# A change to a kernel

A Trainium2 kernel in raw Bass. Each change is traced through the code before it is run; then its result is given, and at the end why.

## The inputs

From the reference program:

~~~python
D_MODEL = 1024
BATCH = 1
SEQ = 1024
DEPTH = 1
CTX_LEN = 256
GRID_W = 64
N_MIXERS = 3
ALPHA = (2 * DEPTH) ** 0.25
BETA = (8 * DEPTH) ** -0.25
LN_EPS = 1e-6
RMS_EPS = 1e-6
N_MOD = 6
FFN_HIDDEN = -(-8 * D_MODEL // (3 * 256)) * 256
POOL_WINDOWS = (2, 4, 8, 16)
N_POOL_GROUPS = len(POOL_WINDOWS)
POOL_GROUP_DIM = D_MODEL // N_POOL_GROUPS
HGRN_HEAD_DIM = 128
HGRN_HEADS = D_MODEL // HGRN_HEAD_DIM
HGRN_CHUNK = 64
NA_HEAD_DIM = 64
NA_HEADS = D_MODEL // NA_HEAD_DIM
NA_ROWS = 8
NA_COLS = 16
NA_QBLOCK = 16
NA_KBAND = 32
N_POOL_LAYERS = len(range(0, DEPTH, N_MIXERS))
N_HGRN_LAYERS = len(range(1, DEPTH, N_MIXERS))
N_NA_LAYERS = len(range(2, DEPTH, N_MIXERS))
DEPTH_2 = 2
EPS = 1e-6
DA_HEADS = 8
DA_QK_DIM = 64
DA_V_DIM = 2 * DA_QK_DIM
DA_WIDTH = DA_HEADS * DA_V_DIM
Q_BLOCK = 128
ML_HEADS = 4
ML_QK_DIM = 128
ML_V_DIM = 256
ML_WIDTH = ML_HEADS * ML_V_DIM
ML_CHUNK = 128
CONV_WIDTH = 4
SG_GROUPS = 8
SG_CHUNK = 128
SG_WIDTH = 2 * D_MODEL
def setup_inputs(seed=0):
    out = dict(first_inputs(seed))
    for name, value in second_inputs(seed + 1).items():
        if name != "x":
            out[name + "_2"] = value
    return out
def setup_inputs(seed=0):
    import zlib
    import numpy as np
    out = dict(_drawn_inputs(seed))
    spreads = {}
    factors = {'pool_scale': 8.0,
     'l0_b_igate_2': 64.0,
     'l0_conv_b_2': 4.337,
     'l0_lambda_k2_2': 7.049,
     'l1_sg_norm_g_2': 3.525}
    for name, (base, spread) in spreads.items():
        noise = np.random.default_rng([zlib.crc32(name.encode()), seed]).standard_normal(out[name].shape)
        drawn = base * np.exp(spread * noise) if base else spread * noise
        out[name] = __import__('jax').numpy.asarray(drawn.astype(out[name].dtype))
    for name, factor in factors.items():
        out[name] = (out[name] * factor).astype(out[name].dtype)
    return out
~~~

## The kernel

This version passes the check below. Parts that the changes do not touch are left out, as marked.

~~~python
import math
from contextlib import ExitStack
import numpy as np
import concourse.bass as bass
from concourse import mybir
F32 = mybir.dt.float32
F32R = mybir.dt.float32r
BF16 = mybir.dt.bfloat16
ALU = mybir.AluOpType
ACT = mybir.ActivationFunctionType
AX_X = mybir.AxisListType.X
P = 128
T = 1024
HALF = 512
# ... lines 15 to 91 left out
def turn_event(i, part):
    return i if i < 4 else 4 + 2 * (i - 4) + part
# ... lines 94 to 105 left out
    def __init__(self, sem, per=1, prime=0, first=0, base=0):
        self.sem, self.per, self.prime, self.first, self.base = sem, per, prime, first, base
    def at(self, turn, event=None):
        event = self.per - 1 if event is None else event
        return (turn - self.first) * self.per + (self.base + self.prime * self.per + event + 1)
def build(nc, x_t, params, mod_w, pool_w, w_in, w_c, edges, w_spatial, b_spatial, out):
    with ExitStack() as ctx:
# ... lines 113 to 130 left out
        h_hi = fixed("h_hi", [P, KT, T], F32R)
# ... lines 132 to 210 left out
        (t2_hi, _), (t2_lo, o_t2l) = (take(f"t2_{n}", [P, KT // 2, HALF], F32R) for n in ("hi", "lo"))
# ... lines 212 to 251 left out
        (mq_hi, o_q), (mq_lo, _) = (take(f"ml_{n}", [P, T], F32R) for n in ("qh", "ql"))
        (mi_hi, o_i), (mi_lo, _) = (take(f"ml_{n}", [P, T], F32R) for n in ("ih", "il"))
        (mk_hi, o_k), (mk_lo, _) = (take(f"ml_{n}", [P, T], F32R) for n in ("kh", "kl"))
        (kw_hi, o_w), (kw_lo, _) = (take(f"ml_{n}", [P, NC, P], F32R) for n in ("wh", "wl"))
        (va_hi, o_v), (va_lo, _) = (take(f"ml_{n}", [P, NC, VA], F32R) for n in ("vh", "vl"))
# ... lines 257 to 303 left out
        ps = ctx.enter_context(nc.psum_tensor("ps", [P, 4 * T], F32))
        PS = [ps[:, n * T:(n + 1) * T] for n in range(4)]
# ... lines 306 to 324 left out
        def after(earlier, total, per=1):
# ... lines 326 to 362 left out
        a_qh, a_ql, a_kh, a_kl, a_v, a_z = (beat(f"a_{n}", 2) for n in ("qh", "ql", "kh", "kl", "v", "z"))
        a_vtr, a_vh, a_vl = beat("a_vtr", 2), beat("a_vh", 2), beat("a_vl", 2)
        a_score, a_max, a_exp = beat("a_score", 16), beat("a_max", 16), beat("a_exp", 16)
        a_rec, a_nr, a_p0, a_mix = beat("a_rec", 8), beat("a_nr", 8), beat("a_p0", 8), beat("a_mix", 8)
        a_tr, a_hi_d, a_lo_d = beat("a_tr", 12), beat("a_hi_d", 12), beat("a_lo_d", 12)
# ... lines 368 to 398 left out
        def _(sp):
# ... lines 400 to 550 left out
        def _(pool):
# ... lines 552 to 585 left out
            def split_low(use, ns=range(1, 2 * KT, 2)):
                for n in ns:
                    e, k = divmod(n, KT)
                    pool.wait_ge(s_hi.sem, s_hi.at(use, n))
                    pool.tensor_tensor(h_lo[:, k, half_of(e)], input_tile(use, n), h_hi[:, k, half_of(e)].bitcast(F32),
# ... lines 591 to 768 left out
                pool.tensor_tensor(gu_s2[:], gu_s1[:], gate_source(A11), ALU.subtract).then_inc(u_sum.sem, 1)
                pool.wait_ge(u_sum.sem, u_sum.at(f, 2))
                pool.tensor_tensor(gu_s4[:], gate_source(A12), gu_s2[:], ALU.subtract).then_inc(u_sum.sem, 1)
            def gate_low(f, j):
                pool.wait_ge(u_hi.sem, u_hi.at(f, GATE_ORDER.index(j)))
                low, high = (gate_ring(tile, last, j).rearrange("p k f -> p (k f)") for tile, last in ((all_lo, u_lo6), (all_hi, u_hi6)))
                pool.tensor_tensor(low, gate_source(j), high.bitcast(F32), ALU.subtract).then_inc(u_lo.sem, 1)
            def values_low(d):
                hi, lo = (tile[:].rearrange("p k f -> p (k f)") for tile in turned_values(d))
                pool.wait_ge(c_hi_done.sem, c_hi_done.at(TC_SG + d))
                pool.tensor_tensor(lo, raw[C][:], hi.bitcast(F32), ALU.subtract).then_inc(c_split.sem, 1)
            def slab_low(q, n):
                b, s = divmod(n, 2)
                pool.wait_ge(o_hi.sem, o_hi.at(q, n))
                pool.tensor_tensor(wlo[s][:, 4 * b:4 * b + 4, :].rearrange("p k f -> p (k f)"), raw[s][:, half_of(b)],
                                   whi[s][:, 4 * b:4 * b + 4, :].rearrange("p k f -> p (k f)").bitcast(F32), ALU.subtract)\
                    .then_inc(o_lo.sem, 1)
            def y_low(d):
                hi, lo = sy[d // 2 % 2][d % 2]
                pool.wait_ge(e_yh.sem, e_yh.at(d))
                pool.tensor_tensor(lo[:], uz[d % 2][:], hi[:].bitcast(F32), ALU.subtract).then_inc(e_yl.sem, 1)
            def spatial_low(g):
                pool.wait_ge(w_h.sem, w_h.at(g))
                pool.tensor_tensor(wr_lo[:], wr[:], wr_hi[:].bitcast(F32), ALU.subtract).then_inc(w_l.sem, 1)
            pool.wait_ge(v_sq.sem, v_sq.at(NC * SV_SETS - 1))
            pool.wait_ge(v_st[0].sem, v_st[0].at(SV_SETS // 2 - 1))
            gate_sums(0)
            for j in GATE_ORDER:
                gate_low(0, j)
            gate_sums(1)
            for j in GATE_ORDER:
                gate_low(1, j)
            values_low(0)
            gate_sums(2)
            for j in GATE_ORDER:
                gate_low(2, j)
            spatial_low(0)
            with pool.Fori(3, LAST_GATE) as f:
                gate_sums(f)
                for j in GATE_ORDER:
                    gate_low(f, j)
            gate_sums(LAST_GATE)
            for j in GATE_ORDER:
                gate_low(LAST_GATE, j)
            values_low(1)
            for n in range(4):
                slab_low(0, n)
            y_low(0)
            y_low(1)
            spatial_low(1)
            values_low(2)
            for q in range(SG_PAIRS):
                last = q == SG_PAIRS - 1
                if q > 0:
                    slab_low(q, 2)
                    slab_low(q, 3)
                values_low(2 * q + 3)
                y_low(2 * q + 2)
                if last:
                    split_c(TC_SG + SG_TILES)
                else:
                    slab_low(q + 1, 0)
                    slab_low(q + 1, 1)
                    values_low(2 * q + 4)
                y_low(2 * q + 3)
                if not last:
                    spatial_low(q + 2)
            pool.wait_ge(o_mm.sem, o_mm.at(SG_PAIRS - 1))
            split_in(T_SG, 0, T_SG // 2 + SG_TILES + SG_PAIRS)
            pool.wait_ge(refill.sem, refill.at(1))
            residual(1, range(LAST_ON_POOL))
        @block.tensor
        def _(pe):
            pe.sem_inc(in_mm.sem, in_mm.prime)
            pe.sem_inc(c_mm.sem, c_mm.prime)
            def three(dst, w_h, w_l, r_h, r_l, first, last):
                pe.matmul(dst, w_h, r_h, start=first, stop=False, skip_group_check=True)
                pe.matmul(dst, w_h, r_l, start=False, stop=False, skip_group_check=True)
                return pe.matmul(dst, w_l, r_h, start=False, stop=last, skip_group_check=True)
            def keep_running(dst, slot, n):
                for _ in range(n):
                    pe.matmul(dst, whi[slot][:, 0, :], whi[slot][:, 0:4, :].rearrange("p k f -> p (k f)"), start=True, stop=True,
                              skip_group_check=True)
            def project(n, slot, stream=in_split, done=in_mm, bank=None, between=None):
                dst = PS[slot if bank is None else bank]
                pe.wait_ge(stream.sem, stream.at(n))
                for t0 in (0, HALF):
                    if t0 and between is not None:
                        between()
                    for k in range(KT):
                        mm = three(dst[:, t0:t0 + HALF], whi[slot][:, k, :], wlo[slot][:, k, :],
                                   h_hi[:, k, t0:t0 + HALF], h_lo[:, k, t0:t0 + HALF], k == 0, k == KT - 1)
                mm.then_inc(done.sem, 1)
            def project_first(use, slabs, between):
                for slot, split, value, _, _ in slabs:
                    pe.wait_ge(split.sem, value)
                if use == 1:
                    keep_running(PS[slabs[0][3]][:, 0:HALF], slabs[0][0], 6)
                for e in range(2):
                    cols = half_of(e)
                    for k in range(KT):
                        n = e * KT + k
                        pe.wait_ge(s_lo[n % 2].sem, s_lo[n % 2].at(use, n // 2))
                        for slot, _, _, bank, done in slabs:
                            mm = three(PS[bank][:, cols], whi[slot][:, k, :], wlo[slot][:, k, :],
                                       h_hi[:, k, cols], h_lo[:, k, cols], k == 0, k == KT - 1)
                            if k == KT - 1 and done[e] is not None:
                                mm.then_inc(done[e].sem, 1)
                        if e == 0:
                            between(k)
            def project_quarter(n, slot, part):
                t0 = part // 2 * HALF
                if part == 0:
                    pe.wait_ge(in_split.sem, in_split.at(n))
                for k in range(part % 2 * (KT // 2), (part % 2 + 1) * (KT // 2)):
                    mm = three(PS[slot][:, t0:t0 + HALF], whi[slot][:, k, :], wlo[slot][:, k, :],
                               h_hi[:, k, t0:t0 + HALF], h_lo[:, k, t0:t0 + HALF], k == 0, k == KT - 1)
                if part == 3:
                    mm.then_inc(in_mm.sem, 1)
            def out_half(slot, d, e, dst, r_h, r_l, done, n):
                cols = slice(e * HALF, (e + 1) * HALF)
                mm = three(dst[:, cols], whi[slot][:, d, :], wlo[slot][:, d, :], r_h[:, cols], r_l[:, cols], True, True)
                mm.then_inc((done if d == KT - 1 and n == 1 else out_mm).sem, 1)
            def project_out(n, o, r_h, r_l, slot=C, split=c_split, done=c_mm):
                pe.wait_ge(split.sem, split.at(n))
                for d in range(KT):
                    for e in range(2):
                        if d >= 2:
                            pe.wait_ge(out_ev.sem, out_ev.at(o, 2 * (d - 2) + e))
                        else:
                            pe.wait_ge(out_ev.sem, out_ev.at(o - 1, 2 * (KT - 2 + d) + e))
                        out_half(slot, d, e, PS[2 + d % 2], r_h, r_l, done, e)
            def project_out_in(n, o, r_h, r_l, slot):
                project_out(n, o, r_h, r_l, slot, in_split, in_mm)
            def sum_part(bank, weights, k, tile, opens=True):
                for g in range(4):
                    mm = pe.matmul(bank[32 * g:32 * g + 32, :], weights, tile[:, g * P:(g + 1) * P],
                                   start=(opens and k == 0), stop=(k == KT - 1), skip_group_check=True)
                return mm
            def stat_part(norm, e, k, tile, opens=True):
                return sum_part(stat_bank[norm][e], ones[:, 0:32], k, tile, opens)
            def weighted_parts(e, k):
                n = e * KT + k
                columns = [tile[:, k:k + 1].to_broadcast([P, 32]) for tile in (gain_sq, gain_shift)]
                pe.wait_ge(n_cent.sem, n_cent.at(1, n))
                sum_part(cross_bank[e], columns[1], k, resid[:, k, half_of(e)])
                pe.wait_ge(n_sq.sem, n_sq.at(1, n))
                sum_part(gain_bank[e], columns[0], k, sq[n % 4][:], opens=False)
                stat_part(1, e, k, sq[n % 4][:], opens=False).then_inc(n_ssum.sem, 1)
            def mean_part(norm, e, k):
                mm = stat_part(norm, e, k, resid[:, k, half_of(e)])
                if k == KT - 1:
                    mm.then_inc(n_mean_mm.sem, 1)
            def square_part(norm, e, k):
                place = square_place(norm, e * KT + k)
                pe.wait_ge(n_sq.sem, n_sq.at(square_turn(norm), place))
                stat_part(norm, e, k, sq[place % 4][:]).then_inc(n_ssum.sem, 1)
            def spread(norm, e, tile):
                for g in range(4):
                    mm = pe.matmul(wide_bank[norm][e][:, g * P:(g + 1) * P], ident[:, 32 * g:32 * g + 1].to_broadcast([P, P]), tile[:],
                                   start=True, stop=True, skip_group_check=True)
                return mm
            def spread_mean(norm, e):
                pe.wait_ge(n_mean.sem, n_mean.at(norm, e))
                spread(norm, e, mean_q[e]).then_inc(n_mean_wide.sem, 1)
            def spread_rstd(norm, e):
# ... lines 935 to 962 left out
            def mod_block(n):
# ... lines 964 to 966 left out
                for k in range(KT):
                    row = k % 4 * 32
                    mm = pe.matmul(mod_bank[row:row + 1, :], silu_c[:, k:k + 1],
                                   mod_big[n % MOD_BUFFERS][:, k, :], start=(k < 4), stop=(k >= 4), skip_group_check=True)
                mm.then_inc(mod_mm.sem, 1)
            def mod_columns(n):
                pe.wait_ge(mod_out.sem, mod_out.at(n))
                for j in range(HALF // P):
                    col = MOD_ORDER[n] * (HALF // P) + j
                    mm = pe.matmul(mod_cols[n // 2][:, col:col + 1], mod_row[n % 2][:, j * P:(j + 1) * P], ones[:, 0:1],
                                   start=True, stop=True, skip_group_check=True)
                mm.then_inc(mod_turn.sem, 1)
            def pool_tile(j):
# ... lines 980 to 984 left out
                for t0 in (0, HALF):
                    for k in range(2):
                        mm = pe.matmul(pool_bank[e][:, t0:t0 + HALF], pw[:, g, k, e * P:(e + 1) * P],
                                       acc[:, 2 * g + k, t0:t0 + HALF], start=(k == 0), stop=(k == 1),
                                       skip_group_check=True)
# ... lines 990 to 1042 left out
            FFN_INPUT = {A11: (h_hi[:, low_k, 0:HALF], h_lo[:, low_k, 0:HALF]), A12: (h_hi[:, high_k, 0:HALF], h_lo[:, high_k, 0:HALF]),
                         S4: (h_hi[:, high_k, HALF:T], h_lo[:, high_k, HALF:T]), A22: (h_hi[:, low_k, HALF:T], h_lo[:, low_k, HALF:T]),
# ... lines 1045 to 1058 left out
            def ffn_regular():
                for i, (j, rows, e, bank) in enumerate(FIRST_PRODUCTS):
                    pe.wait_ge(r_lo.sem, r_lo.at(1, block_event(1, j)))
                    w_h, w_l = ring(all_hi, 1, 0, j), ring(all_lo, 1, 0, j)
                    for k in range(KT // 2):
                        row = rows * (KT // 2) + k
                        mm = three(BANK[bank], w_h[:, k, :], w_l[:, k, :], h_hi[:, row, half_of(e)], h_lo[:, row, half_of(e)],
# ... lines 1066 to 1124 left out
                if d < 2:
                    for k in range(4 * d, 4 * d + 4):
                        pe.wait_ge(out_ev.sem, out_ev.at(F_TILES - 2, KT + k))
                        mean_part(1, 0, k)
                if d == 3:
                    spread_mean(1, 0)
                if d >= 3:
                    pe.wait_ge(out_ev.sem, out_ev.at(F_TILES - 1, 2 * (d - 3) + 1))
                    mean_part(1, 1, d - 3)
                if d >= 4:
                    weighted_parts(0, d - 4)
            out_pass(F_TILES - 2, 1, 2 * KT, slabs, True, ffn_means, last=True)
            for k in range(5, KT):
                pe.wait_ge(out_ev.sem, out_ev.at(F_TILES - 1, 2 * k + 1))
                mean_part(1, 1, k)
            for k in range(4, 6):
                weighted_parts(0, k)
            spread_mean(1, 1)
            for k in range(6, KT):
                weighted_parts(0, k)
            spread_rstd(1, 0)
            for k in range(3):
                weighted_parts(1, k)
            spread_rstd(2, 0)
            def second_sums(k):
                for n in range(3 + 2 * k, min(5 + 2 * k, KT)):
                    weighted_parts(1, n)
                if k == 4:
                    spread_rstd(1, 1)
                if k == 6:
                    spread_rstd(2, 1)
            project_first(1, [(C, c_split, c_split.at(C_GATES), 0, (None, c_mm)),
                              (0, in_split, in_split.at(IN_DA), 3, (in_half, in_mm))], second_sums)
            score_bank = (PS[0], PS[1])
            turn_bank = PS[2][:, 0:HALF]
            value_bank = PS[2][:, HALF:T]
            def da_half(h, s, e, ks=range(KT)):
                slot, t0 = s % 2, e * HALF
                if e == 0 and ks[0] == 0:
                    pe.wait_ge(in_split.sem, in_split.at(4 * h + (IN_DA + s)))
                for k in ks:
                    mm = three(PS[3][:, t0:t0 + HALF], whi[slot][:, k, :], wlo[slot][:, k, :],
                               h_hi[:, k, t0:t0 + HALF], h_lo[:, k, t0:t0 + HALF], k == 0, k == KT - 1)
                if ks[-1] == KT - 1:
                    mm.then_inc((in_half, in_mm)[e].sem, 1)
            def da_out_half(h, d, n):
                e = da_halves(d)[n]
                if d == 0 and n == 0:
                    pe.wait_ge(c_split.sem, c_split.at(C_DA + h))
                if d == 0:
                    pe.wait_ge(a_yl.sem, a_yl.at(h, e))
                if d >= 1:
                    pe.wait_ge(out_ev.sem, out_ev.at(OUT_DA + h, 2 * (d - 1) + da_halves(d - 1).index(e)))
                out_half(C, d, e, PS[3], y_hi, y_lo, c_mm, n)
            def da_scores(h, i):
                if i == 0:
                    pe.wait_ge(a_kl.sem, a_kl.at(h, 0))
                if i == HALF // P:
                    pe.wait_ge(a_kl.sem, a_kl.at(h, 1))
                    pe.wait_ge(a_vl.sem, a_vl.at(h))
                cols = slice(i * P, (i + 1) * P)
                if i >= 1:
                    pe.wait_ge(a_exp.sem, a_exp.at(h, 2 * (i - 1)))
                    pe.wait_ge(a_mix.sem, a_mix.at(h, i - 1))
                for c in range(2):
                    pe.matmul(score_bank[c][:, cols], ident_b[:], mask_b[:], start=True, stop=False, skip_group_check=True)
                for t0 in range(0, (i + 1) * P, HALF):
                    t1 = min(t0 + HALF, (i + 1) * P)
                    diagonal = t1 == (i + 1) * P
                    for n, (q, k) in enumerate(((q_hi, k_hi), (q_hi, k_lo), (q_lo, k_hi))):
                        for c in range(2):
                            rows = slice(c * DA_QK, (c + 1) * DA_QK)
                            mm = pe.matmul(score_bank[c][:, t0:t1], q[rows, cols], k[rows, t0:t1],
                                           start=(n == 0 and not diagonal), stop=(n == 2), skip_group_check=True)
                            if diagonal and n == 2:
                                mm.then_inc(a_score.sem, 1)
            def da_turn(h, i, part):
                pe.wait_ge(a_mix.sem, a_mix.at(h, i))
                if part == 1 or i >= 1:
                    pe.wait_ge(a_lo_d.sem, a_lo_d.at(h, turn_event(i, part) - 1))
# ... lines 1205 to 1210 stand in the diff
                    pe.wait_ge(a_vl.sem, a_vl.at(h))
                if j == 2:
                    pe.wait_ge(a_o.sem, a_o.at(h, 1))
                    pe.wait_ge(a_sq.sem, a_sq.at(h, 1))
                first_col = j % 2 * 2 * P
                for b in range(2 * j + 2):
                    both = b <= 2 * j
                    slots = slice(2 * b, 2 * b + (2 if both else 1))
                    mm = three(value_bank[:, first_col:first_col + (2 if both else 1) * P], v_hi[:, b, :], v_lo[:, b, :],
                               a_hi[:, slots, :].rearrange("p b q -> p (b q)"), a_lo[:, slots, :].rearrange("p b q -> p (b q)"),
                               b == 0, b == 2 * j + 1)
                if j % 2 == 1:
                    mm.then_inc(a_pv.sem, 1)
            def da_squares(h, last=False):
                pe.wait_ge(a_sq.sem, a_sq.at(h))
                pe.wait_ge(a_o.sem, a_o.at(h))
                if not last:
                    pe.wait_ge(a_vl.sem, a_vl.at(h + 1))
                for g in range(4):
                    mm = pe.matmul(norm_stat(last)[32 * g:32 * g + 32, :], ones[:, 0:32], da_sq[:, g * QUARTER:(g + 1) * QUARTER],
                                   start=True, stop=True, skip_group_check=True)
                mm.then_inc(a_ss.sem, 1)
            def da_spread(h, last=False):
                pe.wait_ge(a_r.sem, a_r.at(h, 2))
                for g in range(4):
                    dst = norm_wide(last, g // 2)[:, g % 2 * QUARTER:(g % 2 + 1) * QUARTER]
                    for part in (da_rq_hi, da_rq_lo):
                        mm = pe.matmul(dst, row_of[:, g:g + 1].to_broadcast([P, P]), part[:], start=(part is da_rq_hi),
                                       stop=(part is da_rq_lo), skip_group_check=True)
                mm.then_inc(a_r.sem, 1)
            def da_head(h, first=False, last=False):
                out = not first
                pe.wait_ge(a_kl.sem, a_kl.at(h, 0))
                if out:
                    pe.wait_ge(out_ev.sem, out_ev.at(OUT_DA + h - 2))
                da_half(h, DA_Z_SLAB, 0, range(0, KT // 2))
                if out:
                    da_values(h - 1, KT // 2 - 1)
                da_scores(h, 0)
                pe.wait_ge(a_v.sem, a_v.at(h))
                for e in range(2):
                    for b in range(4):
                        mm = pe.transpose(score_bank[e][:, HALF + b * P:HALF + (b + 1) * P],
                                          v_t[:, (4 * e + b) * P:(4 * e + b + 1) * P], ident[:])
                    mm.then_inc(a_vtr.sem, 1)
                da_half(h, DA_Z_SLAB, 0, range(KT // 2, KT))
                if out:
                    da_squares(h - 1)
                da_scores(h, 1)
                pe.wait_ge(a_kl.sem, a_kl.at(h, 1))
                da_half(h, DA_Z_SLAB, 1)
                da_turn(h, 0, 0)
                da_scores(h, 2)
                da_turn(h, 1, 0)
                pe.wait_ge(a_z.sem, a_z.at(h, 0))
                da_half(h + 1, DA_V_SLAB, 0)
                if out:
                    da_spread(h - 1)
                da_values(h, 0)
                da_turn(h, 2, 0)
                da_scores(h, 3)
                pe.wait_ge(a_z.sem, a_z.at(h, 1))
                da_half(h + 1, DA_V_SLAB, 1)
                da_turn(h, 3, 0)
                da_scores(h, 4)
                pe.wait_ge(a_v.sem, a_v.at(h + 1))
                if out:
                    pe.wait_ge(a_z.sem, a_z.at(h))
                    for d in DA_TILES[3]:
                        for n in range(2):
                            da_out_half(h - 1, d, n)
                for i in range(4, KT):
                    s, e = (DA_Q_SLAB, DA_K_SLAB)[(i - 4) // 2], i % 2
                    tiles = DA_TILES[i] if out else ()
                    if out:
                        da_out_half(h - 1, tiles[0], 0)
                    if last and i >= 5:
# ... lines 1288 to 1293 stand in the diff
                        da_scores(h, 7)
                        if not last:
                            if out:
                                pe.wait_ge(out_ev.sem, out_ev.at(OUT_DA + h - 1, 2 * tiles[0]))
                            da_half(h + 1, s, e)
                    if not last and i >= 5:
                        before = (a_ql, a_ql, a_kl)[i - 5]
                        pe.wait_ge(before.sem, before.at(h + 1, (0, 1, 0)[i - 5]))
                    if out:
                        da_out_half(h - 1, tiles[0], 1)
                    for d in tiles[1:]:
                        da_out_half(h - 1, d, 0)
                        if d == tiles[1] and i < 5:
                            da_turn(h, i, 0)
                        da_out_half(h - 1, d, 1)
                    if i < 6:
                        da_scores(h, i + 1)
                    if not last and i != 6:
                        if out:
                            pe.wait_ge(out_ev.sem, out_ev.at(OUT_DA + h - 1, 2 * tiles[-1]))
                        da_half(h + 1, s, e)
                    da_turn(h, i, 1)
            for n, (s, e) in enumerate((s, e) for s in (DA_Q_SLAB, DA_K_SLAB) for e in range(2)):
                read = (a_v, a_ql)[n // 2]
                pe.wait_ge(read.sem, read.at(0, e))
                da_half(0, s, e)
            pe.wait_ge(g_in.sem, 2)
            pe.wait_ge(a_row.sem, 1)
            da_head(0, first=True)
            with pe.Fori(1, DA_HEADS - 1) as h:
                da_head(h)
            da_head(DA_HEADS - 1, last=True)
            da_values(DA_HEADS - 1, KT // 2 - 1)
            project_quarter(IN_ML + 1, 1, 0)
            da_squares(DA_HEADS - 1, last=True)
            project_quarter(IN_ML + 1, 1, 1)
            da_spread(DA_HEADS - 1, last=True)
            for part in (2, 3):
                project_quarter(IN_ML + 1, 1, part)
            pe.wait_ge(a_yl.sem, a_yl.at(DA_HEADS - 1))
            project_out(C_DA + DA_HEADS - 1, OUT_DA + DA_HEADS - 1, y_hi, y_lo)
            def ml_head(h, last=False):
                n, cn = IN_ML + 8 * h + 2, C_ML + 2 * h
                def turn_keys():
                    pe.wait_ge(out_ev.sem, out_ev.at(OUT_ML + 2 * h - 1))
                    pe.wait_ge(m_silu.sem, m_silu.at(h, 1))
                    turn_tiles(PS[2], lambda b: kt[:, b * P:(b + 1) * P], m_ktr.sem)
                def turn_values(e):
                    pe.wait_ge(m_vt.sem, m_vt.at(h, e))
                    turn_tiles(PS[e], lambda b: (mt, kt)[e][:, b * P:(b + 1) * P], m_vtr.sem)
                pe.wait_ge(m_conv.sem, m_conv.at(h, 3))
                project(n, 0, between=turn_keys)
                pe.wait_ge(m_qkl.sem, m_qkl.at(h, 1))
                for c in range(NC):
                    cols = slice(c * CHUNK, (c + 1) * CHUNK)
                    mm = three(PS[3][:, cols], mk_hi[:, cols], mk_lo[:, cols], mq_hi[:, cols], mq_lo[:, cols], True, True)
                mm.then_inc(m_s.sem, 1)
                pe.wait_ge(m_conv.sem, m_conv.at(h, 7))
                project(n + 1, 1, between=lambda: turn_values(0))
                pe.wait_ge(m_vl.sem, m_vl.at(h, 3))
                project_quarter(n + 2, 0, 0)
                turn_values(1)
                project_quarter(n + 2, 0, 1)
                def state_part(c):
                    if c >= 2:
                        pe.wait_ge(m_c.sem, m_c.at(h, c - 2))
                    dst = PS[3][:, (c % 2) * HALF:(c % 2) * HALF + VA]
                    three(dst, kw_hi[:, c, :], kw_lo[:, c, :], va_hi[:, c, :], va_lo[:, c, :], True, True)\
                        .then_inc(m_p.sem, 1)
                pe.wait_ge(m_kwl.sem, m_kwl.at(h))
                pe.wait_ge(m_vl.sem, m_vl.at(h))
                pe.wait_ge(m_am.sem, m_am.at(h))
                state_part(0)
                pe.wait_ge(m_qkl.sem, m_qkl.at(h, 2))
                pe.wait_ge(m_al.sem, m_al.at(h))
                for c in range(NC):
                    if c + 1 < NC - 1:
                        state_part(c + 1)
                    if c >= 2:
                        pe.wait_ge(m_hm.sem, m_hm.at(h, c - 2))
# ... lines 1374 to 1451 left out
            def value_part(c, k, dst, w_h, w_l, first, last):
                cols = slice(c * CHUNK, (c + 1) * CHUNK)
                return three(dst, h_hi[:, k, cols], h_lo[:, k, cols], w_h, w_l, first, last)
# ... lines 1455 to 1526 left out
            def sg_spatial(d):
# ... lines 1528 to 1531 left out
                for c in range(NC):
                    pe.matmul(spatial[:, c, :, :], v_h[:, c, :], wr_both[:, :, c, :], start=True, stop=False, skip_group_check=True)
                    mm = pe.matmul(spatial[:, c, 0, :], v_l[:, c, :], wr_hi[:, c, :], start=False, stop=True, skip_group_check=True)
# ... lines 1535 to 1615 left out
        def _(act):
# ... lines 1617 to 1700 left out
            def split_high(use, n):
                e, k = divmod(n, KT)
                act.wait_ge(s_tmp.sem, s_tmp.at(use, n))
                act.activation(h_hi[:, k, half_of(e)], input_tile(use, n), ACT.Copy).then_inc(s_hi.sem, 1)
# ... lines 1705 to 1785 left out
            for k in range(KT // 2):
                turned_high(t_sum, t_sum.at(KT + k), h_hi[:, k, HALF:T], t4_raw[:, k, :])
# ... lines 1788 to 1869 left out
            turn_bank = PS[2][:, 0:HALF]
# ... lines 1871 to 1892 left out
            def da_turned(h, i, part):
                slots, blocks = turned_slots(i, part)
                act.wait_ge(a_tr.sem, a_tr.at(h, turn_event(i, part)))
                act.activation(a_hi[:, slots, :], turn_bank[:, 0:blocks * P].rearrange("p (b q) -> p b q", q=P), ACT.Copy)\
# ... lines 1897 to 2271 left out
            def fourth_high(k):
                act.wait_ge(tin_sum.sem, tin_sum.at(k))
                act.activation(h_hi[:, k, HALF:T], g4_raw[:, k, :], ACT.Copy).then_inc(tin_hi.sem, 1)
# ... lines 2275 to 2322 left out
        def _(dve):
# ... lines 2324 to 2428 left out
            def split_low(use, n):
                e, k = divmod(n, KT)
                dve.wait_ge(s_hi.sem, s_hi.at(use, n))
                dve.tensor_tensor(h_lo[:, k, half_of(e)], input_tile(use, n), h_hi[:, k, half_of(e)].bitcast(F32),
# ... lines 2433 to 2513 left out
            for k in half_k:
                turned_low(KT + k, h_lo[:, k, HALF:T], t4_raw[:, k, :], h_hi[:, k, HALF:T])
# ... lines 2516 to 2633 left out
            turn_bank = PS[2][:, 0:HALF]
# ... lines 2635 to 2665 left out
            def da_turn_low(h, i, part):
                slots, blocks = turned_slots(i, part)
                dve.wait_ge(a_hi_d.sem, a_hi_d.at(h, turn_event(i, part)))
                dve.tensor_tensor(a_lo[:, slots, :], turn_bank[:, 0:blocks * P].rearrange("p (b q) -> p b q", q=P),
                                  a_hi[:, slots, :].bitcast(F32), ALU.subtract).then_inc(a_lo_d.sem, 1)
# ... lines 2671 to 2949 left out
            def gate_inputs(k):
                (h11, l11), (h21, l21), (h12, l12), (h22, l22) = (
                    [tile[:, row, half_of(e)].bitcast(F32) for tile in (h_hi, h_lo)]
# ... lines 2953 to 2979 left out
            for k in range(KT // 2):
                dve.wait_ge(tin_hi.sem, tin_hi.at(3 * KT // 2 + k))
                dve.tensor_tensor(h_lo[:, k, HALF:T], g4_raw[:, k, :], h_hi[:, k, HALF:T].bitcast(F32), ALU.subtract).then_inc(tin_lo.sem, 1)
# ... lines 2983 to 3170 left out
~~~

## The check

Each version is built for the chip and then run in the instruction-level simulator with its race detector on. The run must end, and the outputs must be finite and agree with the reference within bounds. A version can fail by a data race, a semaphore race, a deadlock, NaN or inf, wrong values, a read of memory that it has not written, or a refusal by the build. The simulator fills memory that was never written with NaN and refuses most reads of bytes that still belong to an earlier tile.

## Change 1, to the kernel above

~~~diff
--- before.py
+++ after.py
@@ -1205,6 +1205,15 @@
                 for b in range(4 * part, min(4 * part + 4, i + 1)):
                     mm = pe.transpose(turn_bank[:, (b % 4) * P:(b % 4 + 1) * P], p_0[i % 2][:, b * P:(b + 1) * P], ident[:])
                 mm.then_inc(a_tr.sem, 1)
+            def keep_head(i):
+                if i == 4:
+                    pe.wait_ge(a_lo_d.sem, a_lo_d.at(0, turn_event(4, 0) - 1))
+                    for _ in range(8):
+                        pe.matmul(turn_bank, h_hi[:, 0, 0:P], h_hi[:, 0, 0:HALF], start=True, stop=True, skip_group_check=True)
+                else:
+                    for _ in range(14):
+                        pe.matmul(value_bank[:, 2 * P:HALF], h_hi[:, 0, 0:P], h_hi[:, 0, 0:2 * P], start=True, stop=True,
+                                  skip_group_check=True)
             def da_values(h, j):
                 pe.wait_ge(a_lo_d.sem, a_lo_d.at(h, turn_event(2 * j + 1, (2 * j + 1) // 4)))
                 if j == 0:
@@ -1288,6 +1297,8 @@
                         keep_running(PS[3][:, half_of(1 - da_halves(tiles[0])[0])], C, 12)
                     if i % 2 == 0:
                         da_values(h, i // 2 - 1)
+                    if first and i in (4, 7):
+                        keep_head(i)
                     if i >= 5 or not tiles[1:]:
                         da_turn(h, i, 0)
                     if i == 6:
~~~

### Trace

1. Hunk by hunk.
 - Hunk 1 defines `keep_head(i)` on the tensor queue. For i == 4 it waits on `a_lo_d` and issues 8 matmuls into `turn_bank` = `PS[2][:, 0:HALF]`. Otherwise it issues 14 matmuls into `value_bank[:, 2 * P:HALF]`, columns 256..511 of the other bank of `PS[2]`. Both read `h_hi[:, 0, ...]`.
 - Hunk 2 calls it in `da_head` when `first and i in (4, 7)`, after the even-i `da_values` and before `da_turn(h, i, 0)`. No semaphore is incremented.

2. Operands. `PS[2]` spans 1024 fp32, so `turn_bank` is one 2 KiB bank and `value_bank` the next. The first form has a 128x128 stationary and 512 moving columns into 512 outputs. The second has 256 moving columns into 256 outputs. Neither crosses a bank. `h_hi` is F32R with 128 partitions, the same tile that `da_half` streams. Operands are legal. Both bank names are assigned before `da_head(0, first=True)` runs.

3. Is `h_hi[:, 0, 0:512]` written, and still in place? `project_first` waits for `s_lo` of every n before its products. The low split reads `h_hi` after `s_hi`, so an `s_lo` arrival implies the high part exists. Head 0 comes later in the same queue. The same head reads all of `h_hi` through `da_half(h + 1, s, e)`, also after `keep_head(7)`, since i == 7 ends with such a call. The input therefore has to stay until after these reads. Closed by that later `da_half(1, DA_K_SLAB, 1)`.

4. i = 4, h = 0. `turn_event(4, 0)` is 4, so the wait is `a_lo_d.at(0, 3)`. Could a reader of `turn_bank` still be active? The last write was `da_turn(0, 3, 0)`, event 3. ScalarE copies it in `da_turned`, then VectorE waits `a_hi_d.at(h, 3)`, reads the same bank and increments `a_lo_d`. Event 3 therefore covers both readers. ScalarE's next read of the bank waits on `a_tr` event 4, which PE has not sent. Bank and quadrants are free of other engines on the printed readers.

5. Can the new wait hang? Event 3 needs only `a_tr` event 3, issued earlier in the head. `da_values(0, 1)`, directly before it, already waits `a_lo_d.at(0, turn_event(3, 0))` = event 3. The new wait is already satisfied when reached. No later `a_lo_d` event can stand in for it, because event 4 needs the transpose after it.

6. Does the dummy data reach the transposes? With `first`, `tiles` is empty, so `not tiles[1:]` holds and `da_turn(0, 4, 0)` follows. It writes b = 0..3, all 512 columns, before `a_tr` fires. The Trainium skill's PSUM page says matmuls complete in program order and that nothing accumulates in a packed set of transposes with the clearing flag. Is the transpose protected from adding onto the dummy? `pe.transpose` takes no accumulate argument here. Columns 0..511 are overwritten.

7. i = 7, h = 0. Nothing is awaited. Who may be reading the value bank? `da_values(0, 1)` at i = 4 wrote columns 256..511 and sent `a_pv`, starting readers on other engines. At i = 6 `da_values(0, 2)` waits `a_o.at(h, 1)` and `a_sq.at(h, 1)`, then writes columns 0..255 of that same bank. j = 2 sends no `a_pv`, since `j % 2 == 1` is false. No new reader is released before j = 3. The bodies behind `a_o` and `a_sq` are left out. The two waits sit where the bank is reused for its second half, and j = 3 has no such wait of its own. They thus cover both quarters of the first half. PE is past them at i = 7.

8. Do the `start=True` dummies damage j = 2's unread sums? On the skill's PSUM rule, `first_mm` clears bits over the bank but leaves data. Group j = 2 ended at b = 5 in the preceding trip, so nothing adds to columns 0..255 afterwards. The dummies address 256..511 only. j = 3's own b = 0 product has start True and clears the bank's bits anyway.

9. Does dummy data survive in columns 256..511? `da_values(0, 3)`, run in head 1, has `first_col` = 256. Its b = 0 product covers 256 columns with `start=True` and overwrites them; b = 7 adds over 128. `a_pv` follows only then. No accumulator group is open across i = 7: j = 2 is closed, j = 3 not begun.

10. Neighbours: the score products use 64-row tiles, but they target `PS[0]` and `PS[1]`. `da_half` targets `PS[3]`. No row-tile mix enters either touched bank.

11. No fault is found. The riskiest access is the unwaited write to `value_bank[:, 2 * P:HALF]` at i = 7. It is closed by `pe.wait_ge(a_o.sem, a_o.at(h, 1))` with its `a_sq` partner at i = 6, and by j = 3's opening product. The residual doubt is the unprinted readers behind those beats. The forecast is a pass.

Verdict before the run: it passes the check (chance of passing: 92 in 100).

### Result

The version passed the check.

## Why change 1 passed

A near version failed with a data race:

~~~text
PsumBankConflict: PSUM bank conflict (core 0): Activation READ(ps) and the earlier PE WRITE(ps) both use PSUM bank 6, partitions 0-31, and nothing orders them: the earlier instruction is PE instruction #4073 and engine Activation is only synchronized with PE instructions through #4060.
Prior Instruction I-4466 :  PE Matmult out=[dt.float32@ps_set+3072:[[4096, 128], [1, 512]]] in=[dt.float32r@h_hi_54_set:[[8192, 128], [1, 512]], dt.float32r@h_hi_54_set:[[8192, 128], [1, 128]]] start_tensor_calc=True stop_tensor_calc=True tile_size=(128, 128) tile_position=(0, 0) 
[cut]
~~~

From that version to this one:

~~~diff
--- before.py
+++ after.py
@@ -850,7 +850,4 @@
                     pe.matmul(dst, whi[slot][:, 0, :], whi[slot][:, 0:4, :].rearrange("p k f -> p (k f)"), start=True, stop=True,
                               skip_group_check=True)
-            def keep_head(n):
-                for _ in range(n):
-                    pe.matmul(PS[3][:, 0:HALF], h_hi[:, 0, 0:P], h_hi[:, 0, 0:HALF], start=True, stop=True, skip_group_check=True)
             def project(n, slot, stream=in_split, done=in_mm, bank=None, between=None):
                 dst = PS[slot if bank is None else bank]
@@ -1209,4 +1206,13 @@
                     mm = pe.transpose(turn_bank[:, (b % 4) * P:(b % 4 + 1) * P], p_0[i % 2][:, b * P:(b + 1) * P], ident[:])
                 mm.then_inc(a_tr.sem, 1)
+            def keep_head(i):
+                if i == 4:
+                    pe.wait_ge(a_lo_d.sem, a_lo_d.at(0, turn_event(4, 0) - 1))
+                    for _ in range(8):
+                        pe.matmul(turn_bank, h_hi[:, 0, 0:P], h_hi[:, 0, 0:HALF], start=True, stop=True, skip_group_check=True)
+                else:
+                    for _ in range(14):
+                        pe.matmul(value_bank[:, 2 * P:HALF], h_hi[:, 0, 0:P], h_hi[:, 0, 0:2 * P], start=True, stop=True,
+                                  skip_group_check=True)
             def da_values(h, j):
                 pe.wait_ge(a_lo_d.sem, a_lo_d.at(h, turn_event(2 * j + 1, (2 * j + 1) // 4)))
@@ -1293,5 +1299,5 @@
                         da_values(h, i // 2 - 1)
                     if first and i in (4, 7):
-                        keep_head(8 if i == 4 else 10)
+                        keep_head(i)
                     if i >= 5 or not tiles[1:]:
                         da_turn(h, i, 0)
~~~

The change adds filler products to head 0, so each must hit a bank with no reader in flight. The near version wrote `PS[3][:, 0:HALF]`, which is `ps+3072`, bank 6. The message names one of those writes and an Activation read.

The pair is likely the i = 7 call. At i = 6, `da_half(h + 1, s, e)` fills that half with the K slab (e = 0) and signals `in_half`. The wait on `a_kl.at(h + 1, 0)` stands after `keep_head`, so the fillers ran unordered with ScalarE's read. From #4060 to #4073 are 13 instructions: 3 transposes of `da_turn(0, 6, 1)` plus 10 fillers, if waits are not counted. The i = 4 call was covered by the wait on `a_v.at(h + 1)`.

This version moves both calls to `PS[2]`. At i = 4, `a_lo_d.at(0, 3)` says VectorE has finished with `turn_bank`, and its own wait on `a_hi_d` puts ScalarE's copy earlier. At i = 7, `da_values(0, 2)` has already waited for `a_o.at(h, 1)` and `a_sq.at(h, 1)`, and j = 2 sends no `a_pv`. The fillers stay in columns 256..511, which j = 3 opens afresh. The rule, from the message and the PSUM page, is that two engines may not touch one bank and quadrant unordered.

On a chip. No chip run of this version is shown, and a pass in the simulator leaves that open.

The trace in hindsight. The forecast was right. Steps 4 and 7 decided it: the beats that free each bank of `PS[2]`. Step 3 is false in its closure, "Closed by that later `da_half(1, DA_K_SLAB, 1)`": with e = 1 that call reads columns 512..1023, while the fillers read 0..511. A later read of 0..511 is `da_half(h, DA_Z_SLAB, 0, ...)` in head 1. Its words "reads all of `h_hi`" do not hold for that one call either. The conclusion stands. Step 7 rested on the left-out readers behind `a_o` and `a_sq`; the pass shows, for the simulator, that no reader of the bank was left unordered.

To carry over. When filler matmuls go into a PSUM bank, find the last real product there that has released its readers and check that the wait for those readers comes before the filler on the tensor queue, not a few lines after it.
